# Hybrid transformer stack with gathered-expert layers over 256 tokens

A Trainium2 kernel in raw Bass, and a series of changes to it. Each change is traced through the code, then its result is given.

The kernel keeps the activations transposed in `xT` and `hT` and runs its layers in turn, with `arena` reused as scratch by each layer. Every instruction is appended to one of five queues (`pe`, `ve`, `ac`, `po`, `sp`) together with the instructions that it waits for, and `emit` turns these into semaphore waits. Weights stream by DMA through the four slots of `wring`, each refilled after its last reader. Matmul results go to the eight banks of `PS`, and `bank_free` holds the reader after which a bank may be written again. `phase()` collects the last instruction of each compute queue, and writers into reused `arena` memory wait for those.

## The inputs

The reference program's inputs, by name, type and shape:

~~~text
x: float32 [1, 256, 1024]
ev_norm_mix: float32 [1, 1024]
ev_w_in: float32 [1, 1024, 2576]
ev_conv_w: float32 [1, 31, 512]
ev_conv_b: float32 [1, 512]
ev_conv_ln_g: float32 [1, 512]
ev_conv_ln_b: float32 [1, 512]
ev_gate_w2: float32 [1, 16, 256]
ev_gate_b: float32 [1, 256]
ev_gla_norm_g: float32 [1, 128]
ev_w_out: float32 [1, 1024, 1024]
od_norm_mix: float32 [1, 1024]
od_w_in: float32 [1, 1024, 3088]
od_fgate_b: float32 [1, 16]
od_q_norm_g: float32 [1, 64]
od_k_norm_g: float32 [1, 64]
od_w_out: float32 [1, 1024, 1024]
ffn_norm: float32 [2, 1024]
peer_wq: float32 [2, 1024, 2048]
peer_keys: float32 [2, 8, 2, 128, 128]
peer_u: float32 [2, 16384, 1024]
peer_v: float32 [2, 16384, 1024]
c_2: float32 [1, 1024]
rel_bias_2: float32 [32, 8]
ada_w_2: float32 [1, 1024, 6144]
ada_b_2: float32 [1, 6144]
norm1_g_2: float32 [1, 1024]
norm2_g_2: float32 [1, 1024]
w_in_2: float32 [1, 1024, 4888]
cmp_pos_2: float32 [1, 32, 64]
cmp_k_w1_2: float32 [1, 2048, 64]
cmp_k_w2_2: float32 [1, 64, 64]
cmp_v_w1_2: float32 [1, 2048, 64]
cmp_v_w2_2: float32 [1, 64, 64]
q_norm_g_2: float32 [1, 64]
k_norm_g_2: float32 [1, 3, 64]
w_up_nsa_2: float32 [1, 512, 1024]
w_up_sb_2: float32 [1, 512, 1024]
w_out_2: float32 [1, 1024, 1024]
mlp_w1_2: float32 [1, 1024, 4096]
mlp_w2_2: float32 [1, 4096, 1024]
~~~

## The kernel

This version passes the check below. Parts that the changes do not touch are left out, as marked.

~~~python
from contextlib import ExitStack
import numpy as np
import concourse.bass as bass
from concourse import mybir
F32 = mybir.dt.float32
U32 = mybir.dt.uint32
ALU = mybir.AluOpType
ACT = mybir.ActivationFunctionType
AX = mybir.AxisListType.X
T = 256
D = 1024
NEG = -1e30
EPS = 1e-6
PAIRS = [(i, j) for i in range(16) for j in range(16) if (i + 1) * (j + 1) <= 16]
NP = len(PAIRS)
WSLOT = 4096
NW = 4
NG = 10
EV_RANGES = [(512, 1024), (0, 512), (1024, 1536), (2560, 2576), (1536, 2048), (2048, 2560)]
OD_RANGES = [(0, 512), (512, 1024), (3072, 3088), (1024, 1536), (1536, 2048), (2048, 2560), (2560, 3072)]
FULL = [(0, 512), (512, 1024)]
WQ_RANGES = [(i * 512, i * 512 + 512) for i in range(4)]
ADA_RANGES = [(i * 512, i * 512 + 512) for i in range(12)]
W1_RANGES = [(i * 512, i * 512 + 512) for i in range(8)]
W2_RANGES = [(i * 128, i * 128 + 128) for i in range(8)]
UP_RANGES = [(0, 1024)]
QPERM = [h * 64 + i for c in range(4) for h in (c, c + 4) for i in range(64)]
IN_ORDER = (QPERM + list(range(512, 768)) + list(range(768, 896)) + list(range(1024, 1152))
            + list(range(896, 1024)) + list(range(1152, 1304)) + list(range(1304, 4888)))
IN_RANGES = [(0, 512), (512, 1024), (1024, 1304), (1304, 1816), (1816, 2328), (2328, 2840),
             (2840, 3352), (3352, 3864), (3864, 4376), (4376, 4888)]
CST = {}
_n = 0
for _name, _w in [("ident", 128), ("ones", 128), ("bd64", 128), ("ntri", 128), ("nones", 128), ("sbm", 128), ("flip", 128),
                  ("fmask", 384), ("gm", 7 * 64), ("reset", 256), ("hot", 384), ("iota", NP), ("negrow", 8),
                  ("cneg", 2 * 16), ("cok", 2 * 16)]:
    CST[_name] = (_n, _n + _w)
    _n += _w
NCST = _n
COL = {}
_n = 0
for _name, _w in [("ev_g", 8), ("od_g", 8), ("f0", 8), ("f1", 8), ("n1", 8), ("n2", 8), ("cw", 124), ("cb", 4),
                  ("lng", 4), ("lnb", 4), ("gb", 2), ("glag", 1), ("qg", 1), ("kg", 1), ("fb", 1), ("c", 8), ("adab", 48),
                  ("q2", 1), ("k2", 3), ("pos", 32), ("kw2", 64), ("vw2", 64)]:
    COL[_name] = (_n, _n + _w)
    _n += _w
NCOL = _n
def constants():
    c = np.zeros((128, NCST), np.float32)
    def put(name, a):
        lo, hi = CST[name]
        c[: a.shape[0], lo:hi] = a.reshape(a.shape[0], -1)
    p = np.arange(128)
    put("ident", np.eye(128))
    put("ones", np.ones((128, 128)))
    put("nones", -np.ones((128, 128)))
    put("flip", np.eye(128)[::-1])
    put("bd64", (p[:, None] // 64 == p[None, :] // 64) * 1.0)
    put("ntri", (p[:, None] >= p[None, :]) * -1.0)
    put("sbm", np.where(p[:, None] < p[None, :], 0.0, NEG))
    causal = np.where(p[None, :] <= p[:, None], 0.0, NEG)
    put("fmask", np.concatenate([np.zeros((128, 128)), causal, causal], 1))
    gm = np.zeros((128, 7, 64))
    s, t = p % 64, np.arange(64)
    gm[:, 0] = s[:, None] == t[None, :]
    for lv in range(1, 7):
        g = 1 << lv
        gm[:, lv] = (s[:, None] // g == t[None, :] // g) & (s[:, None] % g < g // 2) & (t[None, :] % g >= g // 2)
    put("gm", gm)
    put("reset", np.tile((np.arange(256) % 64 != 0) * 1.0, (128, 1)))
    dist = 255 - np.arange(384)
    n = np.maximum(dist, 0)
    nf = np.maximum(n, 1).astype(np.float32)
    large = 16 + (np.log(nf / np.float32(16)) / np.float32(np.log(8.0)) * np.float32(16)).astype(np.int32)
    bucket = np.where(n < 16, n, np.minimum(large, 31))
    hot = np.zeros((33, 384))
    hot[bucket, np.arange(384)] = 1.0
    hot[:, dist < 0] = 0.0
    hot[32, dist < 0] = 1.0
    put("hot", hot)
    put("iota", np.tile(np.arange(NP), (128, 1)))
    put("negrow", np.full((33, 8), NEG))
    ok = np.zeros((128, 2, 16))
    for tile in range(2):
# ... lines 85 to 90 left out
    def __init__(self, queue, fn, waits, sem):
        self.queue, self.fn, self.waits, self.sem = queue, fn, waits, sem
        self.value, self.signals = 0, sem is not None
def leaves(waits):
    for w in waits:
        if isinstance(w, (list, tuple)):
            yield from leaves(w)
        elif w is not None:
            yield w
class Queue:
    def __init__(self, own):
        self.own, self.items = own, []
    def __call__(self, fn, *waits, dma=None):
        ins = Ins(self, fn, list(leaves(waits)), dma)
        for w in ins.waits:
            w.signals = True
        self.items.append(ins)
        return ins
    @property
    def last(self):
        return self.items[-1] if self.items else None
def flat(pieces):
    at, out = 0, []
    for w in pieces:
        out.append((at, w))
        at += 128 * w
    return out, at
def widths(ranges, kc):
    return [(hi - lo) * kc for lo, hi in ranges]
WEIGHTS = {
    "ev_in": widths(EV_RANGES, 8), "ev_out": widths(FULL, 8), "od_in": widths(OD_RANGES, 8),
    "od_out": widths(FULL, 8), "wq0": widths(WQ_RANGES, 8), "wq1": widths(WQ_RANGES, 8),
    "ada": widths(ADA_RANGES, 8), "in2": widths(IN_RANGES, 8),
    "cw1": [4096], "upn": widths(UP_RANGES, 4), "ups": widths(UP_RANGES, 4), "out2": widths(FULL, 8),
    "w1": widths(W1_RANGES, 8), "w2": widths(W2_RANGES, 32),
}
def program(nc, io, stop=99):
    ctx = ExitStack()
    with ctx:
        sem = lambda name: ctx.enter_context(nc.semaphore(name))
        sb = lambda name, n: ctx.enter_context(nc.sbuf_tensor(name, [128, n], F32))
        wring = [sb(f"w{i}", WSLOT) for i in range(NW)]
        xTt = sb("xT", 2048)
        hTt = sb("hT", 2048)
        cst = sb("cst", NCST)
        col = sb("col", NCOL)
        small = sb("small", 256 + 256 + 64)
        AR = 25600
        arena = sb("arena", AR)
        arena_u = arena[:, :].bitcast(U32)
        PS = ctx.enter_context(nc.psum_tensor("PS", [128, 8, 512], F32))
        pe, ve, ac, po, sp = (Queue(sem(f"s_{n}")) for n in ("pe", "ve", "ac", "po", "sp"))
        wsem = [sem(f"s_w{i}") for i in range(NW)]
        gsem = [sem(f"s_g{i}") for i in range(NG)]
        s_cst, s_col, s_x, s_misc, s_key, s_bw, s_br, s_out = (
            sem(n) for n in ("s_cst", "s_col", "s_x", "s_misc", "s_key", "s_bw", "s_br", "s_out"))
        def C(name, rows=128):
            lo, hi = CST[name]
            return cst[0:rows, lo:hi]
        def P(name, i=None):
            lo, hi = COL[name]
            return col[:, lo:hi] if i is None else col[:, lo + i:lo + i + 1]
        xT = xTt[:, :].rearrange("p (c t) -> p c t", c=8)
        hT = hTt[:, :].rearrange("p (c t) -> p c t", c=8)
        ident = C("ident")
        ones = C("ones")
        l_cst = sp(lambda e: e.dma_start(cst[:, :], io["cst"]), dma=s_cst)
        l_x = sp(lambda e: e.dma_start(xTt[:, :], io["xT"]), dma=s_x)
        l_col = sp(lambda e: e.dma_start(col[:, :], io["cols"]), dma=s_col)
        gw2 = small[0:16, 0:256]
        tbl = small[0:33, 512:520]
        l_gw2 = sp(lambda e: e.dma_start(gw2, io["gw2"]), dma=s_misc)
        l_tbl = sp(lambda e: e.dma_start(small[0:32, 512:520], io["rel"]), dma=s_misc)
        READY = [l_cst, l_col, l_tbl, l_x]
        ring = {"n": 0, "free": [None] * NW}
        def load(name, piece):
            i = ring["n"] % NW
            ring["n"] += 1
            assert ring["free"][i] != "held"
            pieces, _ = flat(WEIGHTS[name])
            at, w = pieces[piece]
            src = io[name][at:at + 128 * w].rearrange("(p f) -> p f", p=128)
            dst = wring[i][:, 0:w]
            ins = sp(lambda e: e.dma_start(dst, src), ring["free"][i], dma=wsem[i])
            ring["free"][i] = "held"
            return i, dst, ins
        def release(slot, reader):
            ring["free"][slot] = reader
        bank_free = [None] * 8
        def mm(out, lhsT, rhs, start, stop, *waits, skip=False):
            return pe(lambda e: e.matmul(out, lhsT, rhs, start=start, stop=stop, skip_group_check=skip), *waits)
        def transpose(out, in_, *waits):
            return pe(lambda e: e.transpose(out, in_, ident), *waits)
        def act(out, in_, func, *waits, **kw):
            return ac(lambda e: e.activation(out, in_, func, **kw), *waits)
        def tt(out, a, b, op, *waits):
            return ve(lambda e: e.tensor_tensor(out, a, b, op), *waits)
        def ts(out, a, s1, op0, *waits, s2=None, op1=None):
            if op1 is None:
                return ve(lambda e: e.tensor_scalar(out, a, s1, None, op0), *waits)
            return ve(lambda e: e.tensor_scalar(out, a, s1, s2, op0, op1), *waits)
        def stt(out, a, s, b, op0, op1, *waits):
            return ve(lambda e: e.scalar_tensor_tensor(out=out, in0=a, scalar=s, in1=b, op0=op0, op1=op1), *waits)
        def vcopy(out, in_, *waits):
            return ve(lambda e: e.tensor_copy(out, in_), *waits)
        def red(out, in_, op, *waits, negate=False):
            return ve(lambda e: e.tensor_reduce(out, in_, AX, op, negate=negate), *waits)
        def recip(out, in_, *waits):
            return ve(lambda e: e.reciprocal(out, in_), *waits)
        MUL, ADD, SUB, MAX, MIN, EQ, GT = ALU.mult, ALU.add, ALU.subtract, ALU.max, ALU.min, ALU.is_equal, ALU.is_gt
        state = {"barrier": []}
        def phase():
            state["barrier"] = [q.last for q in (pe, ve, ac, po) if q.last is not None]
            return state["barrier"]
        cursor = {"bank": 0}
        def next_bank(banks):
            b = banks[cursor["bank"] % len(banks)]
            cursor["bank"] += 1
            return b
        def lin_T(name, piece, src, kc, n, evict, *waits, banks=(0, 1, 2, 3, 4, 5, 6, 7), width=128):
            slot, w, arrived = load(name, piece)
            wv = w.rearrange("p (k n) -> p k n", k=kc)
            ncols = wv.shape[2]
            for j in range((ncols + 127) // 128):
                m = min(128, ncols - 128 * j)
                b = next_bank(banks)
                out = PS[0:m, b, 0:256]
                for k in range(kc):
                    last = mm(out, wv[:, k, 128 * j:128 * j + m], src[:, k, :], k == 0, k == kc - 1,
                              *([arrived, bank_free[b], *waits] if k == 0 else []))
                bank_free[b] = evict(j, out, last)
            release(slot, last)
            return last
        def lin_row(w, arrived, src, kc, cols, evict, *waits, banks=(0, 1, 2, 3, 4, 5, 6, 7)):
            lo, hi = cols
            for t in range(2):
                b = next_bank(banks)
                out = PS[:, b, 0:hi - lo]
                for k in range(kc):
                    last = mm(out, src[:, k, 128 * t:128 * t + 128], w[:, k, lo:hi], k == 0, k == kc - 1,
                              *([arrived, bank_free[b], *waits] if k == 0 else []))
                bank_free[b] = evict(t, out, last)
            return last
        def rms_T(gname, sq, r, *waits):
# ... lines 235 to 243 left out
            for c in range(8):
                last = stt(hT[:, c, :], xT[:, c, :], P(gname, c), r, MUL, MUL, *([i_rr, *waits] if c == 0 else []))
            return last
        epst = small[:, 520:521]
# ... lines 248 to 251 left out
        def even_layer():
            A = lambda a, n: arena[:, a:a + n]
# ... lines 254 to 281 left out
            gates = []
            lin_T("ev_in", 0, hT, 8, 512, lambda j, ps, last: gates.append(
                act(gate[:, j, :], ps, ACT.Sigmoid, last)) or gates[-1], h_ok)
            us = []
            lin_T("ev_in", 1, hT, 8, 512, lambda j, ps, last: us.append(
                tt(up[:, j, 30:286], ps, gate[:, j, :], MUL, last, gates[j], z)) or us[-1])
            conv = []
# ... lines 289 to 293 left out
            qks = []
            lin_T("ev_in", 2, hT, 8, 512, lambda j, ps, last: qks.append(
                act(qk[:, j, :], ps, ACT.Copy, last, scale=0.125 if j < 2 else 1.0)) or qks[-1])
            gl = []
            lin_T("ev_in", 3, hT, 8, 16, lambda j, ps, last: gl.append(
                act(glr[0:16, :], ps, ACT.Copy, last)) or gl[-1])
            x_in = []
# ... lines 301 to 308 left out
            slot, w, arr = load("ev_in", 4)
            last = lin_row(w.rearrange("p (k n) -> p k n", k=8), arr, hT, 8, (0, 512),
                           lambda t, ps, last: vs.append(act(vrow[:, t, :], ps, ACT.Copy, last)) or vs[-1])
            release(slot, last)
            lin_T("ev_in", 5, hT, 8, 512, lambda j, ps, last: rs.append(
                act(rT[:, j, :], ps, ACT.Silu, last)) or rs[-1])
            i_abs = act(w0, bf, ACT.Abs, x_in)
# ... lines 316 to 447 left out
        def bv_raw(c):
            base = 2304 + 1024 + 4 * 286 + 1024 + 1024 + 1024 + 1024 + 256
            return arena[:, base + 256 * c:base + 256 * c + 256]
        def residual(name, src, kc, deps, gname=None):
            n = len(WEIGHTS[name])
            tiles = 8 // n
            for p in range(n):
                def evict(j, ps, last, p=p):
                    c = p * tiles + j
                    if gname is None:
                        return tt(xT[:, c, :], ps, xT[:, c, :], ADD, last)
                    return stt(xT[:, c, :], ps, gname(c), xT[:, c, :], MUL, ADD, last)
                lin_T(name, p, src, kc, 1024 // n, evict, deps)
        def peer_layer(layer):
            start = phase()
            o = 0
            def take(n):
                nonlocal o
                o += n
                return arena[:, o - n:o]
# ... lines 468 to 490 left out
            NB = 4
# ... lines 492 to 575 left out
            def gather(k, table):
                t, h = units[k]
                for s in range(16):
                    n = g_n[0]
                    g_n[0] += 1
                    j = n % NG
                    ins = po(lambda e, j=j, s=s: e.indirect_dma_start(
                        gbuf[j], None, io[f"{table}{layer}"],
                        bass.IndirectOffsetOnAxis(ap=idx[k % NB][:, s:s + 1], axis=0)),
                        idx_ok[k], g_free[j], *start, dma=gsem[j])
                    arrived[k, table, s] = (j, ins)
                    g_free[j] = consume(k, table, s, j, ins)
            def consume(k, table, s, j, ins):
                t, h = units[k]
                i = k % NB
                if table == "u":
                    u_done[k] = ve(lambda e: e.tensor_tensor_reduce(gbuf[j], gbuf[j], hrow[t], 1.0, 0.0, MUL, ADD,
                                                                    acts[i][:, s:s + 1]), ins, hr[t], v_done.get(k - NB))
                    return u_done[k]
                prev = last_acc[t]
                last_acc[t] = stt(acc[t], gbuf[j], coef[i][:, s:s + 1], acc[t], MUL, ADD, ins, coef_ok[k], prev)
                v_done[k] = last_acc[t]
                return last_acc[t]
            last_acc = list(zero)
            def gelu(k):
                i = k % NB
                g = act(coef[i], acts[i], ACT.Gelu, u_done[k], v_done.get(k - NB))
                coef_ok[k] = tt(coef[i], coef[i], gates[i], MUL, g, gate_ok[k])
            def finish(t):
                for half in range(2):
                    b = next_bank(range(8))
                    for c in range(4):
                        last = transpose(PS[:, b, 128 * c:128 * c + 128], acc[t][:, 512 * half + 128 * c:512 * half + 128 * c + 128],
                                         *([last_acc[t], bank_free[b]] if c == 0 else []))
                    dst = xT[:, 4 * half:4 * half + 4, 128 * t:128 * t + 128]
                    bank_free[b] = tt(dst, PS[:, b, :].rearrange("p (c t) -> p c t", c=4), dst, ADD, last)
# ... lines 612 to 623 left out
            finish(1)
        def softmax_pv(items, logits, bias, v_of, out_of, mult, L, PT, sm, deps, extra=None):
            n = len(items)
            lg, ex, pn, tr, pt, l_use, pt_use = {}, {}, {}, {}, {}, {}, {}
            nb = len(L)
            def stage_a(i):
                b = i % 4
                lg[i] = logits(items[i], PS[:, b, 0:256], PS[:, b, 256:384], [deps, bank_free[b]])
                l, s = L[i % nb], sm[i % nb]
                a = tt(l, PS[:, b, 0:384], bias(items[i]), ADD, lg[i], l_use.get(i - nb))
                bank_free[b] = a
                m1 = red(s[:, 0:1], l[:, 0:256], MAX, a, negate=True)
                m0 = red(s[:, 1:2], l[:, 256:384], MAX, a, negate=True)
                act(l[:, 0:256], l[:, 0:256], ACT.Exp, m0, bias=s[:, 0:1], accum_out=s[:, 2:3])
                ex[i] = act(l[:, 256:384], l[:, 256:384], ACT.Exp, m0, bias=s[:, 1:2], accum_out=s[:, 3:4])
            def stage_b(i):
                l, s = L[i % nb], sm[i % nb]
                a = recip(s[:, 4:6], s[:, 2:4], ex[i])
                if mult is not None:
                    a = tt(s[:, 4:6], s[:, 4:6], mult(items[i]), MUL, a)
                ts(l[:, 0:256], l[:, 0:256], s[:, 4:5], MUL, a)
                pn[i] = ts(l[:, 256:384], l[:, 256:384], s[:, 5:6], MUL, a)
# ... lines 646 to 652 left out
            def stage_c(i):
                p = PT[i % 2]
                out, first, stop, waits = out_of(i, items[i])
                mm(out[:, 0:256], v_of(items[i], 0), p[:, 0:256], first, False, pt[i], waits, skip=True)
                pt_use[i] = mm(out[:, 128:256], v_of(items[i], 1), p[:, 256:384], False, stop, skip=True)
                if extra is not None:
                    extra(i, items[i], out, pt_use[i])
            for i in range(n + 2):
                if i < n:
# ... lines 662 to 666 left out
        def head_norm(src, n, gcol, scale, sq, r, deps, banks):
            w = n * 256
            i_sq = act(sq[:, 0:w], src, ACT.Square, deps)
            done = []
            for i in range(0, w, 512):
                m = min(512, w - i)
                b = next_bank(banks)
                last = mm(PS[:, b, 0:m], C("bd64"), sq[:, i:i + m], True, True, i_sq, bank_free[b])
                bank_free[b] = act(r[:, i:i + m], PS[:, b, 0:m], ACT.Sqrt, last, scale=1.0 / 64, bias=epst)
                done.append(bank_free[b])
            a = recip(r[:, 0:w], r[:, 0:w], done)
            return stt(src, src, gcol, r[:, 0:w], MUL, MUL, a)
        def odd_layer():
            start = phase()
            o = 0
            def take(n):
                nonlocal o
                o += n
                return arena[:, o - n:o]
# ... lines 686 to 691 left out
            L = [take(384) for _ in range(3)]
            PT = [take(384) for _ in range(2)]
# ... lines 694 to 700 left out
            def ev(dst, p, done, scale=1.0):
                return lambda j, ps, last: done.append(act(dst[:, 4 * p + j, :], ps, ACT.Copy, last, *start)) or done[-1]
            dq, dk, dv, df = [], [], [], []
            lin_T("od_in", 0, hT, 8, 512, ev(q, 0, dq), h_ok)
            lin_T("od_in", 1, hT, 8, 512, ev(q, 1, dq))
            lin_T("od_in", 2, hT, 8, 16, lambda j, ps, last: df.append(
                act(fz[0:16, :], ps, ACT.Identity, last, zf, bias=P("fb", 0)[0:16, :])) or df[-1])
            lin_T("od_in", 3, hT, 8, 512, ev(k, 0, dk))
            lin_T("od_in", 4, hT, 8, 512, ev(k, 1, dk))
            for p in range(2):
                slot, w, arr = load("od_in", 5 + p)
                last = lin_row(w.rearrange("p (k n) -> p k n", k=8), arr, hT, 8, (0, 512),
                               lambda t, ps, last, p=p: dv.append(
                                   act(v[:, t, 512 * p:512 * p + 512], ps, ACT.Copy, last, *start)) or dv[-1])
# ... lines 715 to 726 left out
            def logits(h, t1, t0, waits):
                rows = slice(64 * (h % 2), 64 * (h % 2) + 64)
                c = h // 2
                pick = ident[:, h:h + 1].broadcast_to([128, 128])
                mm(t1, q[rows, c, 128:256], k[rows, c, :], True, False, waits, skip=True)
                mm(t1, pick, fz, False, True, skip=True)
                mm(t0, q[rows, c, 0:128], k[rows, c, 0:128], False, False, skip=True)
                return mm(t0, pick, fz[:, 0:128], False, True, skip=True)
            o_done = []
            def out_of(i, h):
                c = h // 2
                b = 6 + c % 2
                return (PS[64 * (h % 2):64 * (h % 2) + 64, b, 0:256], True, True, [bank_free[b]])
            def extra(i, h, out, last):
                if h % 2:
                    b = 6 + (h // 2) % 2
                    bank_free[b] = act(oT[:, h // 2, :], PS[:, b, 0:256], ACT.Copy, last)
                    o_done.append(bank_free[b])
# ... lines 745 to 748 left out
        def last_block():
            start = phase()
            o = 0
            def take(n):
                nonlocal o
                o += n
                return arena[:, o - n:o]
# ... lines 756 to 758 left out
            B = take(8 * 384).rearrange("p (h n) -> p h n", h=8)
            BC = take(256).rearrange("p (k t g c) -> p k t g c", k=2, t=2, g=4)
# ... lines 761 to 765 left out
            ga = take(48).rearrange("p (t n) -> p t n", t=2)
            qb = take(1024).rearrange("p (c t) -> p c t", c=4)
            kb = take(1024).rearrange("p (c t) -> p c t", c=4)
            vb = take(1024).rearrange("p (t n) -> p t n", t=2)
            onsa = take(1024).rearrange("p (c t) -> p c t", c=4)
            osb = take(1024).rearrange("p (c t) -> p c t", c=4)
            ma_f, mb_f = take(2048), take(2048)
            ma, mb = (a.rearrange("p (c t) -> p c t", c=8) for a in (ma_f, mb_f))
            sq, r = take(2048), take(1024)
            L = [take(384) for _ in range(3)]
            PT = [take(384) for _ in range(2)]
# ... lines 777 to 803 left out
            bank_free[6] = i_F
            d_w = sp(lambda e: e.dma_start(io["fd"].rearrange("(h n) -> h n", h=8), Fv[0:8, :]), i_F, dma=s_bw)
            src = bass.AP(io["fd_t"], 0, [[1, 128], [384, 8], [1, 256]])
            d_r1 = sp(lambda e: e.dma_start(ma_f.rearrange("p (h n) -> p h n", h=8), src), d_w, *start, dma=s_br)
            for p in range(4):
                last = mm(PS[:, p, :], C("flip"), ma_f[:, 512 * p:512 * p + 512], True, True, d_r1, bank_free[p])
                i_B = vcopy(B[:, 2 * p:2 * p + 2, 0:256], PS[:, p, :].rearrange("p (h n) -> p h n", h=2), last, *start)
                bank_free[p] = i_B
            i_B = vcopy(B[:, :, 256:384], B[:, :, 128:256], i_B)
            flipped = last
            def modulate(gname, at, scl, tag):
                a = ts(scl, mod[:, 8 + at:16 + at], 1.0, ADD, i_mod, *start)
                h = rms_T(gname, sq, r[:, 0:256], *state["barrier"], a)
                for c in range(8):
                    last = ts(hT[:, c, :], hT[:, c, :], scl[:, c:c + 1], MUL, *([h] if c == 0 else []),
                              s2=mod[:, at + c:at + c + 1], op1=ADD)
                return last
            u_ok = modulate("n1", 0, sc1, 1)
            i_qg = ts(qg, P("q2", 0), 0.125, MUL, *start)
            def cp(dst, done, *ws, func=ACT.Copy, **kw):
                return lambda j, ps, last: done.append(act(dst(j), ps, func, last, *start, *ws, **kw)) or done[-1]
            dqa, dkv, dvn, dga, dqb, dkb, dvb, dma_, dmb = [], [], [], [], [], [], [], [], []
            lin_T("in2", 0, hT, 8, 512, cp(lambda j: qa[:, j, :], dqa), u_ok)
            lin_T("in2", 1, hT, 8, 512, cp(lambda j: kvT[:, j, :], dkv))
            slot, w, arr = load("in2", 2)
            w3 = w.rearrange("p (k n) -> p k n", k=8)
            lin_row(w3, arr, hT, 8, (0, 256), lambda t, ps, last: dvn.append(
                act(vnsa[:, t, :], ps, ACT.Copy, last, *start)) or dvn[-1])
            last = lin_row(w3, arr, hT, 8, (256, 280), lambda t, ps, last: dga.append(
                act(ga[:, t, :], ps, ACT.Sigmoid, last, *start)) or dga[-1])
            release(slot, last)
            lin_T("in2", 3, hT, 8, 512, cp(lambda j: qb[:, j, :], dqb, scale=0.125))
            lin_T("in2", 4, hT, 8, 512, cp(lambda j: kb[:, j, :], dkb))
            slot, w, arr = load("in2", 5)
            last = lin_row(w.rearrange("p (k n) -> p k n", k=8), arr, hT, 8, (0, 512),
                           lambda t, ps, last: dvb.append(act(vb[:, t, :], ps, ACT.Copy, last, *start)) or dvb[-1])
            release(slot, last)
            for p in range(2):
                lin_T("in2", 6 + p, hT, 8, 512, cp(lambda j, p=p: ma[:, 4 * p + j, :], dma_, flipped, func=ACT.Sigmoid))
            for p in range(2):
                u_last = lin_T("in2", 8 + p, hT, 8, 512, cp(lambda j, p=p: mb[:, 4 * p + j, :], dmb, func=ACT.Sigmoid))
            nq = head_norm(qaf, 4, qg, 0.125, sq, r, [dqa, i_qg, u_ok], range(8))
            nk1 = head_norm(kvTf[:, 512:768], 1, P("k2", 1), 1.0, sq, r, [dkv, nq], range(8))
            nk2 = head_norm(kvTf[:, 768:1024], 1, P("k2", 2), 1.0, sq, r, [dkv, nk1], range(8))
            pos = P("pos")
            bl = []
            for a in range(2):
                kview = kvT[:, a, :].rearrange("p (c j) -> p j c", j=16)
                for half in range(2):
                    bl.append(tt(blk[:, a, 16 * half:16 * half + 16, :], kview[:, :, half:half + 15],
                                 pos[:, 16 * half:16 * half + 16].rearrange("p (i o) -> p i o", o=1).broadcast_to([128, 16, 15]),
                                 ADD, dkv, *start))
            slot, w, arr = load("cw1", 0)
            w4 = w.rearrange("p (a i n) -> p a i n", a=2, i=32)
            for a in range(2):
                for hk in range(2):
                    rows = slice(64 * hk, 64 * hk + 64)
                    b = 4 + hk
                    for i in range(32):
                        last = mm(PS[rows, b, 16 * a:16 * a + 15], w4[rows, a, i, :], blk[rows, a, i, :], i == 0, i == 31,
                                  *([arr, bl, bank_free[b]] if i == 0 else []))
            release(slot, last)
            z = ve(lambda e: e.memset(hid, 0.0), *start)
            hv = hid.rearrange("p (a c) -> p a c", a=2)
            for hk in range(2):
                rows = slice(64 * hk, 64 * hk + 64)
# ... lines 870 to 931 left out
            for hk in range(2):
# ... lines 933 to 937 left out
                bank_free[b] = i_pct
            items = [(c, hk, br) for c in range(4) for br in range(2) for hk in range(2)]
            def logits(it, t1, t0, waits):
                c, hk, br = it
                rows = slice(64 * hk, 64 * hk + 64)
                mm(t1, qa[rows, c, 128:256], kvT[rows, 2 + br, :], True, True, waits, skip=True)
                return mm(t0, qa[rows, c, 0:128], kvT[rows, 2 + br, 0:128], False, True, skip=True)
            def out_of(i, it):
                c, hk, br = it
                b = 6 + c % 2
                return (PS[64 * hk:64 * hk + 64, b, 0:256], br == 0, False, [bank_free[b]])
            o_done = []
            def extra(i, it, out, last):
                c, hk, br = it
                if br == 1:
                    for t in range(2):
                        last = mm(out[:, 128 * t:128 * t + 128], vblk[:, hk, c, :], PcT[:, hk, t, :], False, t == 1,
                                  i_pct, i_v, skip=True)
                    if hk == 1:
                        b = 6 + c % 2
                        bank_free[b] = act(onsa[:, c, :], PS[:, b, 0:256], ACT.Copy, last)
                        o_done.append(bank_free[b])
            def mult(it):
                c, hk, br = it
                return g5[:, ::-1, c + 4 * hk, 1 + br]
            softmax_pv(items, logits, lambda it: B[:, it[0] + 4 * it[1], :],
                       lambda it, st: vnsa[:, st, 128 * it[2] + 64 * it[1]:128 * it[2] + 64 * it[1] + 64],
                       out_of, mult, L, PT, sm, [nq, nk1, nk2, dvn, i_B, dga], extra)
            sb_done = stick(qb, kb, vb, osb, sq, r, L, PT, [dqb, dkb, dvb, nk2])
            ym = hT
            up_ok = {}
            slot1, wn, arr1 = load("upn", 0)
# ... lines 970 to 972 left out
            for c in range(8):
# ... lines 974 to 978 left out
                for kk in range(4):
                    lb = mm(pb, wsb[:, kk, 128 * c:128 * c + 128], osb[:, kk, :], kk == 0, kk == 3)
                i1 = tt(ma[:, c, :], pa, ma[:, c, :], MUL, lb, dma_)
                i2 = tt(mb[:, c, :], pb, mb[:, c, :], MUL, lb, dmb)
                bank_free[b] = i2
                up_ok[c] = tt(ym[:, c, :], ma[:, c, :], mb[:, c, :], ADD, i1, i2, u_last)
            release(slot1, lb)
            release(slot2, lb)
            residual("out2", ym, 8, [up_ok[c] for c in range(8)], lambda c: mod[:, 16 + c:17 + c])
            phase()
            u2_ok = modulate("n2", 24, sc2, 2)
            hidT = arena[:, 8192:16384].rearrange("p (c t) -> p c t", c=32)
            h_done = []
            rb = [arena[:, 4096 + 256 * i:4352 + 256 * i] for i in range(4)]
            assert AR >= 16384
            for p in range(8):
                def evict(j, ps, last, p=p):
                    i = 4 * p + j
                    rr = act(rb[i % 4], ps, ACT.Relu, last, *state["barrier"], u2_ok,
                             *([h_done[i - 4]] if i >= 4 else []))
                    h_done.append(tt(hidT[:, i, :], rb[i % 4], rb[i % 4], MUL, rr, *state["barrier"]))
                    return rr
                lin_T("w1", p, hT, 8, 512, evict, u2_ok)
            residual("w2", hidT, 32, h_done, lambda c: mod[:, 40 + c:41 + c])
        def stick(qb, kb, vb, osb, sq, r, L, PT, deps):
            n = 8
            lg, p_ok, o_done = {}, {}, []
            cum_ok, a_use, l_use = {}, {}, {}
            A1 = [sq[:, 384 * i:384 * i + 384] for i in range(3)]
            A2 = [sq[:, 1152 + 384 * i:1152 + 384 * i + 384] for i in range(2)] + [r[:, 0:384]]
            def stage_a(i):
                rows = slice(64 * (i % 2), 64 * (i % 2) + 64)
                c, b = i // 2, i % 4
                ps = PS[:, b, 0:384]
                mm(ps[:, 0:256], kb[rows, c, 0:128], qb[rows, c, :], True, False, deps, bank_free[b], skip=True)
                mm(ps[:, 256:384], kb[rows, c, 128:256], qb[rows, c, 128:256], False, False, skip=True)
                mm(ps[:, 0:128], ident, C("sbm"), False, False, skip=True)
                lg[i] = mm(ps[:, 256:384], ident, C("sbm"), False, False, skip=True)
                x, y = A1[i % 3], A2[i % 3]
                a = act(x, ps, ACT.Abs, lg[i], cum_ok.get(i - 3), deps)
                a = act(x, x, ACT.Exp, a, scale=-1.0)
                a = act(x, x, ACT.Ln, a, bias=onet)
                p_ok[i] = stt(x, ps, 0.0, x, MAX, ADD, a)
            def stage_b(i):
                b = i % 4
                ps = PS[:, b, 0:384]
                x, y = A1[i % 3], A2[i % 3]
                mm(ps[:, 0:256], C("ntri"), x[:, 0:256], False, False, p_ok[i], skip=True)
                mm(ps[:, 128:256], C("nones"), x[:, 256:384], False, False, skip=True)
                cum_ok[i] = mm(ps[:, 256:384], C("ntri"), x[:, 256:384], False, True, skip=True)
                a = act(y, ps, ACT.Exp, cum_ok[i], a_use.get(i - 3), deps)
                bank_free[b] = a
                ob = 6 + (i // 2) % 2
                out = PS[64 * (i % 2):64 * (i % 2) + 64, ob, 0:256]
                mm(out, vb[:, 0, 64 * i:64 * i + 64], y[:, 0:256], True, False, a, bank_free[ob], skip=True)
                a_use[i] = mm(out[:, 128:256], vb[:, 1, 64 * i:64 * i + 64], y[:, 256:384], False, True, skip=True)
                if i % 2:
                    bank_free[ob] = act(osb[:, i // 2, :], PS[:, ob, 0:256], ACT.Copy, a_use[i])
                    o_done.append(bank_free[ob])
            for i in range(n + 1):
                if i < n:
                    stage_a(i)
                if i >= 1:
                    stage_b(i - 1)
            return o_done
# ... lines 1044 to 1046 left out
        fin = phase()
        done = sp(lambda e: e.dma_start(io["out"], xTt[:, :]), *fin, dma=s_out)
        sp(lambda e: e.nop(), done)
        counts = {}
        for q in (pe, ve, ac, po, sp):
            n = 0
            for ins in q.items:
                if ins.sem is not None:
                    counts[id(ins.sem)] = ins.value = counts.get(id(ins.sem), 0) + 16
# ... lines 1056 to 1058 left out
        def emit(q, e):
            seen = {}
            for ins in q.items:
                for w in ins.waits:
                    s = w.sem if w.sem is not None else w.queue.own
# ... lines 1064 to 1077 left out
def pack(w, ranges):
    kc = w.shape[0] // 128
    v = w.reshape(kc, 128, w.shape[1])
    return np.concatenate([np.ascontiguousarray(v[:, :, lo:hi].transpose(1, 0, 2)).reshape(-1) for lo, hi in ranges])
def layout(inputs):
    g = {k: np.asarray(v) for k, v in inputs.items()}
    a = {}
    a["cst"] = constants()
    cols = np.zeros((128, NCOL), np.float32)
    def put(name, m):
        lo, hi = COL[name]
        cols[: m.shape[0], lo:hi] = m
    col = lambda v: v.reshape(-1, 128).T
    twice = lambda v: np.concatenate([v, v], 0)
    put("ev_g", col(g["ev_norm_mix"][0]))
    put("od_g", col(g["od_norm_mix"][0]))
    put("f0", col(g["ffn_norm"][0]))
    put("f1", col(g["ffn_norm"][1]))
    put("n1", col(g["norm1_g_2"][0]))
    put("n2", col(g["norm2_g_2"][0]))
    put("cw", g["ev_conv_w"][0].reshape(31, 4, 128).transpose(2, 0, 1).reshape(128, 124))
    put("cb", col(g["ev_conv_b"][0]))
    put("lng", col(g["ev_conv_ln_g"][0]))
    put("lnb", col(g["ev_conv_ln_b"][0]))
    put("gb", col(g["ev_gate_b"][0]))
    put("glag", col(g["ev_gla_norm_g"][0]))
    put("qg", twice(g["od_q_norm_g"][0])[:, None])
    put("kg", twice(g["od_k_norm_g"][0])[:, None])
    put("fb", g["od_fgate_b"][0][:, None])
    put("c", col(g["c_2"][0]))
    put("adab", col(g["ada_b_2"][0]))
    put("q2", twice(g["q_norm_g_2"][0])[:, None])
    put("k2", twice(g["k_norm_g_2"][0].T))
    put("pos", twice(g["cmp_pos_2"][0].T))
    put("kw2", twice(g["cmp_k_w2_2"][0]))
    put("vw2", twice(g["cmp_v_w2_2"][0]))
    a["cols"] = cols
    a["xT"] = np.ascontiguousarray(g["x"][0].T.reshape(8, 128, T).transpose(1, 0, 2)).reshape(128, 8 * T)
    a["gw2"] = g["ev_gate_w2"][0]
    a["rel"] = g["rel_bias_2"]
    a["ev_in"] = pack(g["ev_w_in"][0], EV_RANGES)
    a["ev_out"] = pack(g["ev_w_out"][0], FULL)
    a["od_in"] = pack(g["od_w_in"][0], OD_RANGES)
    a["od_out"] = pack(g["od_w_out"][0], FULL)
    for i in range(2):
        a[f"wq{i}"] = pack(g["peer_wq"][i], WQ_RANGES)
        a[f"keys{i}"] = np.ascontiguousarray(g["peer_keys"][i].reshape(16, 128, 128).transpose(2, 0, 1)).reshape(-1)
        a[f"u{i}"] = g["peer_u"][i]
        a[f"v{i}"] = g["peer_v"][i]
    a["ada"] = pack(g["ada_w_2"][0], ADA_RANGES)
    a["in2"] = pack(g["w_in_2"][0][:, IN_ORDER], IN_RANGES)
    w1 = [g[n][0].reshape(32, 64, 64).transpose(1, 0, 2).reshape(64, 2048) for n in ("cmp_k_w1_2", "cmp_v_w1_2")]
    a["cw1"] = twice(np.concatenate(w1, 1)).reshape(-1)
    a["upn"] = pack(g["w_up_nsa_2"][0][QPERM], UP_RANGES)
    a["ups"] = pack(g["w_up_sb_2"][0], UP_RANGES)
    a["out2"] = pack(g["w_out_2"][0], FULL)
    a["w1"] = pack(g["mlp_w1_2"][0], W1_RANGES)
    a["w2"] = pack(g["mlp_w2_2"][0], W2_RANGES)
    return {k: np.ascontiguousarray(v) for k, v in a.items()}
def build(arrays, stop=99):
    import concourse.bacc as bacc
    nc = bacc.Bacc("TRN2", target_bir_lowering=False, num_devices=1)
    io = {}
    for name, a in arrays.items():
        io[name] = nc.dram_tensor(f"in_{name}", a.shape, F32, kind="ExternalInput").ap()
    io["out"] = nc.dram_tensor("out_0", (128, 8 * T), F32, kind="ExternalOutput").ap()
    io["fd_t"] = nc.dram_tensor("fd", (8 * 384,), F32, kind="Internal")
    io["fd"] = io["fd_t"].ap()
    program(nc, io, stop)
    return nc
def kernel(**inputs):
    from concourse.bass_utils import run_bass_kernel_spmd as run
    arrays = layout(inputs)
    nc = build(arrays)
    r = run(nc, [{f"in_{k}": v for k, v in arrays.items()}], core_ids=[0])
    out = np.asarray(r.results[0]["out_0"]).reshape(128, 8, T)
    return np.ascontiguousarray(out.transpose(2, 1, 0)).reshape(1, T, D)
~~~

## The check

Each version is built for the chip and then run in the instruction-level simulator with its race detector on. The run must end, and the outputs must be finite and agree with the reference within bounds. A version can fail by a data race (a PSUM bank conflict among them), a semaphore race, a deadlock, NaN or inf, wrong values, a read of memory that it has not written, or a refusal by the build. The simulator fills memory that was never written with NaN and refuses most reads of bytes that still belong to an earlier tile.

## Change 1, to the kernel above

This one passes the check and is taken as given; a later change starts from it.

~~~diff
--- before.py
+++ after.py
@@ -1,7 +1,7 @@
 from contextlib import ExitStack
 import numpy as np
 import concourse.bass as bass
-from concourse import mybir
+import concourse.mybir as mybir
 F32 = mybir.dt.float32
 U32 = mybir.dt.uint32
 ALU = mybir.AluOpType
~~~

## Change 2, on top of change 1

This one passes the check and is taken as given; later changes start from it.

~~~diff
--- before.py
+++ after.py
@@ -124,6 +124,14 @@
     "cw1": [4096], "upn": widths(UP_RANGES, 4), "ups": widths(UP_RANGES, 4), "out2": widths(FULL, 8),
     "w1": widths(W1_RANGES, 8), "w2": widths(W2_RANGES, 32),
 }
+def declare(nc, arrays):
+    io = {}
+    for name, a in arrays.items():
+        io[name] = nc.dram_tensor(f"in_{name}", a.shape, F32, kind="ExternalInput").ap()
+    io["out"] = nc.dram_tensor("out_0", (128, 8 * T), F32, kind="ExternalOutput").ap()
+    io["fd_t"] = nc.dram_tensor("fd", (8 * 384,), F32, kind="Internal")
+    io["fd"] = io["fd_t"].ap()
+    return io
 def program(nc, io, stop=99):
     ctx = ExitStack()
     with ctx:
@@ -1134,21 +1142,12 @@
     a["w1"] = pack(g["mlp_w1_2"][0], W1_RANGES)
     a["w2"] = pack(g["mlp_w2_2"][0], W2_RANGES)
     return {k: np.ascontiguousarray(v) for k, v in a.items()}
-def build(arrays, stop=99):
-    import concourse.bacc as bacc
-    nc = bacc.Bacc("TRN2", target_bir_lowering=False, num_devices=1)
-    io = {}
-    for name, a in arrays.items():
-        io[name] = nc.dram_tensor(f"in_{name}", a.shape, F32, kind="ExternalInput").ap()
-    io["out"] = nc.dram_tensor("out_0", (128, 8 * T), F32, kind="ExternalOutput").ap()
-    io["fd_t"] = nc.dram_tensor("fd", (8 * 384,), F32, kind="Internal")
-    io["fd"] = io["fd_t"].ap()
-    program(nc, io, stop)
-    return nc
 def kernel(**inputs):
-    from concourse.bass_utils import run_bass_kernel_spmd as run
+    import concourse.bacc as _bacc
+    from concourse.bass_utils import run_bass_kernel_spmd as _run
     arrays = layout(inputs)
-    nc = build(arrays)
-    r = run(nc, [{f"in_{k}": v for k, v in arrays.items()}], core_ids=[0])
+    nc = _bacc.Bacc("TRN2", target_bir_lowering=False, num_devices=1)
+    program(nc, declare(nc, arrays))
+    r = _run(nc, [{f"in_{k}": v for k, v in arrays.items()}], core_ids=[0])
     out = np.asarray(r.results[0]["out_0"]).reshape(128, 8, T)
     return np.ascontiguousarray(out.transpose(2, 1, 0)).reshape(1, T, D)
~~~

## Change 3, on top of change 2

~~~diff
--- before.py
+++ after.py
@@ -54,7 +54,6 @@
     put("ident", np.eye(128))
     put("ones", np.ones((128, 128)))
     put("nones", -np.ones((128, 128)))
-    put("flip", np.eye(128)[::-1])
     put("bd64", (p[:, None] // 64 == p[None, :] // 64) * 1.0)
     put("ntri", (p[:, None] >= p[None, :]) * -1.0)
     put("sbm", np.where(p[:, None] < p[None, :], 0.0, NEG))
~~~

The change removes the line of `constants` that writes the reversed identity into the `flip` columns, while `CST` still reserves them. Two things are to be checked: whether the `cst` columns that `C("flip")` reads hold the matrix that the matmuls over `ma_f` need, and whether `B` receives the relative-bias values that `softmax_pv` adds to its logits.

`constants` begins with `c = np.zeros((128, NCST), np.float32)`, and the removed `put` is what laid the reversed identity into the 128 columns that `CST` reserves for `flip`. Without it these columns stay zero, and `l_cst` copies them into `cst`, so they are written memory and not NaN. In `mm(PS[:, p, :], C("flip"), ma_f[:, 512 * p:512 * p + 512], True, True, ...)` they are the stationary operand. Row m of the product should be row 127 - m of `ma_f`; each of the four matmuls now writes 512 columns of zeros.

`vcopy` moves those banks into `B[:, 2 * p:2 * p + 2, 0:256]`, and `B[:, :, 256:384]` is copied from `B[:, :, 128:256]`, so all 8 x 384 columns are zero. For n below 256, `B[p, h, n]` should hold the `fd` entry 384h + 127 - p + n, which stands for distance 128 + p - n. The `logits` of `last_block` only multiply `qa` by `kvT`; the bias added in `stage_a` is what tells keys apart by distance. With zeros added, keys of negative distance enter the Exp at their raw logits and the relative bias is lost. `onsa` mixes in later tokens, and the output is finite but wrong.

Verdict: it gives wrong values.

Result: the version gave wrong values.

~~~text
output 0 (1, 256, 1024): relative error 5.335e-01 (under 2e-2 is asked for); farthest at (0, 13, 663): -196.92184448242188 for 2.187791347503662
~~~

## Change 4, on top of change 2

~~~diff
--- before.py
+++ after.py
@@ -847,7 +847,7 @@
                            lambda t, ps, last: dvb.append(act(vb[:, t, :], ps, ACT.Copy, last, *start)) or dvb[-1])
             release(slot, last)
             for p in range(2):
-                lin_T("in2", 6 + p, hT, 8, 512, cp(lambda j, p=p: ma[:, 4 * p + j, :], dma_, flipped, func=ACT.Sigmoid))
+                lin_T("in2", 6 + p, hT, 8, 512, cp(lambda j, p=p: ma[:, 4 * p + j, :], dma_, func=ACT.Sigmoid))
             for p in range(2):
                 u_last = lin_T("in2", 8 + p, hT, 8, 512, cp(lambda j, p=p: mb[:, 4 * p + j, :], dmb, func=ACT.Sigmoid))
             nq = head_norm(qaf, 4, qg, 0.125, sq, r, [dqa, i_qg, u_ok], range(8))
~~~

The change drops `flipped` from the waits of the Sigmoid evictions that write `ma` in `last_block`. Two things are to be checked: whether each ACT write to `ma` is still ordered after the `C("flip")` matmuls' reads of `ma_f`, which is the same memory, and whether those writes are also ordered after the DMA `d_r1` that fills `ma_f`.

`flipped` is the last of the four `C("flip")` matmuls, which read `ma_f[:, 512 * p:512 * p + 512]` for p = 0 to 3. Each Sigmoid eviction into `ma` still waits on `last`, the eighth matmul of its block in `lin_T("in2", 6 + p, ...)`. That matmul sits on the same `pe` queue, behind the flips: `in2` pieces 0 to 5 alone put 32 + 32 + 32 + 32 + 32 + 16 = 176 matmuls between `flipped` and the first block of piece 6. The Trainium skill's TensorE page states that matmuls start and end in program order. When `last` has completed, all four reads of `ma_f` are over, so the dropped wait asked for something that the kept one already implies.

The DMA `d_r1` writes `ma_f` and signals `s_br`. Every flip matmul carries `d_r1` among its waits, and the value recorded for a DMA advances by 16, the full count. The skill's DMA page says that only the full 16 means all data has landed. The chain is `d_r1`, then the flip matmuls, then `last`, then the Sigmoid write, so no byte of the DMA can arrive over `ma`.

Verdict: it passes the check.

Result: the version passed the check.

## Change 5, on top of change 2

~~~diff
--- before.py
+++ after.py
@@ -1019,9 +1019,7 @@
                 c, b = i // 2, i % 4
                 ps = PS[:, b, 0:384]
                 mm(ps[:, 0:256], kb[rows, c, 0:128], qb[rows, c, :], True, False, deps, bank_free[b], skip=True)
-                mm(ps[:, 256:384], kb[rows, c, 128:256], qb[rows, c, 128:256], False, False, skip=True)
-                mm(ps[:, 0:128], ident, C("sbm"), False, False, skip=True)
-                lg[i] = mm(ps[:, 256:384], ident, C("sbm"), False, False, skip=True)
+                lg[i] = mm(ps[:, 256:384], kb[rows, c, 128:256], qb[rows, c, 128:256], False, False, skip=True)
                 x, y = A1[i % 3], A2[i % 3]
                 a = act(x, ps, ACT.Abs, lg[i], cum_ok.get(i - 3), deps)
                 a = act(x, x, ACT.Exp, a, scale=-1.0)
~~~

The change removes the two matmuls in `stage_a` of `stick` that add `C("sbm")` to the diagonal blocks, and takes `lg[i]` from the second logits matmul. Two things are to be checked: whether the entries of `ps` that `sbm` covers reach zero weight in `y` before the `vb` matmuls, and whether `lg[i]` marks the last write to `ps` before the Abs activation reads it.

In `ps` the partition is the key s and the column is the query t; columns 0:128 and 256:384 are the blocks where keys and queries come from the same 128 tokens. `sbm` holds `NEG` where s >= t, which is 128 * 129 / 2 = 8256 entries per block. With -1e30 added, `x` becomes max(ps, 0) + ln(1 + exp(-|ps|)) = 0 and the last Exp gives `y` = 0. Without it those entries keep their raw logit z, and `x` is the softplus of z, which is positive.

`ntri` then subtracts, for key m, the sum of `x` over all s >= m, and `y` = exp of the remainder is positive for the query's own key and for later keys. Those keys lie in the suffix sum of every earlier key, so they also shrink the weights of the earlier ones. Query 0 shows it: its 128 entries should all be zero, yet `vb` rows now enter its output.

`lg[i]` is now the second logits matmul, the last one that `stage_a` issues into `ps`. Matmuls end in program order, so Abs reads finished values and that order holds. The values themselves lack the strict causal mask, and `osb` carries the wrong sums into the output.

Verdict: it gives wrong values.

Result: the version gave wrong values.

~~~text
output 0 (1, 256, 1024): relative error 8.788e-01 (under 2e-2 is asked for); farthest at (0, 55, 663): 46.33311462402344 for -184.62742614746094
~~~
